# A change to a kernel

A Trainium2 kernel in Tile. Each change is traced through the code before it is run; then its result is given, and at the end why.

## The inputs

From the reference program:

~~~python
D_MODEL = 1024
BATCH = 1
SEQ = 128
DEPTH = 4
DEC_BATCH = 1
DEC_SEQ = 512
PAST_LEN = 128
GRID_W = 64
N_MIXERS = 4
N_REPEAT = DEPTH // N_MIXERS
HEAD_DIM = 64
N_HEADS = D_MODEL // HEAD_DIM
N_KV_HEADS = N_HEADS // 4
Q_BLOCK = 128
NA_WIN_ROWS = 8
NA_WIN_COLS = 16
NA_QCOLS = 16
NA_KCOLS = 32
SWA_WINDOW = 128
MLA_Q_LORA = 256
MLA_KV_LORA = 128
MLA_NOPE = 64
MLA_ROPE = 32
MLA_V = 64
FFN_HIDDEN = ((8 * D_MODEL + 3 * 256 - 1) // (3 * 256)) * 256
ROPE_THETA = 10000.0
EPS = 1e-6
NEG_INF = -1e30
kernel_name = 'hybrid_dit_prefix_context_step'
~~~

The reference program's inputs, by name, type and shape:

~~~text
x_prompt: float32 [1, 128, 1024]
x_sample: float32 [1, 512, 1024]
cache_na_k: float32 [1, 1, 128, 16, 64]
cache_na_v: float32 [1, 1, 128, 16, 64]
cache_swa_k: float32 [1, 1, 128, 4, 64]
cache_swa_v: float32 [1, 1, 128, 4, 64]
cache_mla_ckv: float32 [1, 1, 128, 128]
cache_mla_kpe: float32 [1, 1, 128, 32]
cache_gqa_k: float32 [1, 1, 128, 4, 64]
cache_gqa_v: float32 [1, 1, 128, 4, 64]
c: float32 [1, 1024]
c_ctx: float32 [1024]
norm1_g: float32 [4, 1024]
norm2_g: float32 [4, 1024]
w_mod: float32 [4, 1024, 6144]
b_mod: float32 [4, 6144]
na_w_qkv: float32 [1, 1024, 3072]
na_q_g: float32 [1, 64]
na_k_g: float32 [1, 64]
na_rpb: float32 [1, 16, 15, 31]
na_w_o: float32 [1, 1024, 1024]
swa_w_qkv: float32 [1, 1024, 1536]
swa_q_g: float32 [1, 64]
swa_k_g: float32 [1, 64]
swa_sink: float32 [1, 16]
swa_w_o: float32 [1, 1024, 1024]
mla_w_dq: float32 [1, 1024, 256]
mla_q_lora_g: float32 [1, 256]
mla_w_uq: float32 [1, 256, 1536]
mla_q_nope_g: float32 [1, 64]
mla_q_pe_g: float32 [1, 32]
mla_w_dkv: float32 [1, 1024, 160]
mla_kv_lora_g: float32 [1, 128]
mla_k_pe_g: float32 [1, 32]
mla_w_ukv: float32 [1, 128, 2048]
mla_k_nope_g: float32 [1, 64]
mla_w_o: float32 [1, 1024, 1024]
gqa_w_qkv: float32 [1, 1024, 1536]
gqa_q_g: float32 [1, 64]
gqa_k_g: float32 [1, 64]
gqa_w_o: float32 [1, 1024, 1024]
ffn_w_gate: float32 [4, 1024, 2816]
ffn_w_up: float32 [4, 1024, 2816]
ffn_w_down: float32 [4, 2816, 1024]
~~~

## The kernel

This version passes the check below. Parts that the changes do not touch are left out, as marked.

~~~python
import contextlib
import itertools
import numpy as np
import concourse.bass as bass
from concourse import mybir
F32 = mybir.dt.float32
F32R = mybir.dt.float32r
AF = mybir.ActivationFunctionType
ALU = mybir.AluOpType
AX = mybir.AxisListType
P = 128
D = 1024
ND = 8
NL = 512
NP = 128
T = 640
NTT = 5
DEPTH = 4
NH = 16
HD = 64
HID = 2816
NF = 22
EPS = 1e-6
NEG = -1e30
COLS = ((0, 320), (320, 640))
PERM64 = np.array([*range(0, 16), *range(32, 48), *range(16, 32), *range(48, 64)])
PERM32 = np.array([*range(0, 8), *range(16, 24), *range(8, 16), *range(24, 32)])
NAME = ("na", "swa", "mla", "gqa")
BLK = 512
SLOTS = 4
MORE = {"whi": 5, "wlo": 5, "sum": 4}
PAIRS = ((0, 3), (3, 6), (6, 9), (9, 11))
HALF = ND // 2
LAST, EDGE = 2, 2
MODW, BURST = 256, 4
LEADS = ((3, 2, 1), (3, 2, 1), None, (3.5, 2.25, 1))
AHEAD = 100
def _kp(w):
    n = w.shape[1]
    return w.reshape(-1, P, n).transpose(1, 0, 2)
def weight_plan():
    plan = []
    def add(key, k, n, fn):
        plan.append((key, k, n, fn))
    def head_cols(base, g, perm):
        return np.concatenate([base + (4 * g + i) * HD + perm for i in range(4)])
    def pick(name, cols):
        return lambda a: _kp(a[name][0])[:, :, cols]
    for L in range(DEPTH):
        if L == 2:
            def low(a):
                w = np.concatenate([a["mla_w_dq"][0], a["mla_w_dkv"][0]], axis=1)
                return _kp(w)[:, :, np.concatenate([np.arange(384), 384 + PERM32])]
# ... lines 54 to 60 left out
        else:
# ... lines 62 to 68 left out
            for g in range(4):
                if L or g:
                    add((L, "q", g), 8, 256, pick(name, head_cols(0, g, perm)))
                if L == 0 and g:
                    add((L, "k", g), 8, 256, pick(name, head_cols(1024, g, perm)))
                if L == 0:
                    add((L, "v", g), 8, 256, pick(name, 2048 + 256 * g + np.arange(256)))
        for d in range(ND):
            add((L, "wo", d), 8, P, pick(NAME[L] + "_w_o", np.arange(d * P, d * P + P)))
        for f in range(NF):
            for nm in ("gate", "up"):
                add((L, nm, f), 8, P,
                    lambda a, L=L, nm=nm, f=f: _kp(a["ffn_w_" + nm][L][:, f * P:(f + 1) * P]))
        for p, (i0, i1) in enumerate(PAIRS):
            for d in range(ND):
                rows = np.concatenate([np.arange(f * P, (f + 1) * P) for i in range(i0, i1) for f in (i, i + NF // 2)])
                add((L, "down", p, d), 2 * (i1 - i0), P,
                    lambda a, L=L, d=d, rows=rows: _kp(a["ffn_w_down"][L][rows, d * P:(d + 1) * P]))
    return plan
PLAN = weight_plan()
WIDX, NBLK = {}, 0
# ... lines 90 to 93 left out
COL = {"na_q": 0, "na_k": 1, "mla_qn": 2, "mla_kn": 3, "cq0": 4, "cq1": 5, "ckv": 6}
NCOL = 7
ROW_SPEC = [[("na_k_g", 64)],
# ... lines 97 to 100 left out
ROW, NROW = {}, [0]
# ... lines 102 to 106 left out
def rope_tables(half):
    quarter = half // 2
    inv = (np.float32(10000.0) ** (-np.arange(quarter, dtype=np.float32) / np.float32(quarter))).astype(np.float32)
    t = np.arange(NL)
    ang = np.concatenate([(t // 64).astype(np.float32)[:, None] * inv,
                          (t % 64).astype(np.float32)[:, None] * inv], axis=1)
    c = np.ones((T, half), np.float32)
    s = np.zeros((T, half), np.float32)
    c[:NL] = np.cos(ang)
    s[:NL] = np.sin(ang)
    tab = np.concatenate([c, c, -s, s], axis=1).astype(np.float32)
    return np.ascontiguousarray(tab.reshape(NTT, P, 4 * half).transpose(1, 0, 2))
# ... lines 119 to 132 left out
def swa_masks():
    q = np.arange(P)[:, None]
    k = np.arange(P)[None]
    left = np.where(k >= q, 0.0, NEG)
    right = np.where(k <= q, 0.0, NEG)
    z = np.zeros((P, P))
    return np.concatenate([z, left, z, right, z], axis=1).astype(np.float32)
def to_perm(a):
    return a.reshape(8, 8, 8, *a.shape[1:]).swapaxes(0, 1).reshape(a.shape)
def host_arrays(a):
# ... lines 143 to 152 left out
    def fm(x):
        return np.ascontiguousarray(x.T.reshape(ND, P, -1).transpose(1, 0, 2))
# ... lines 155 to 164 left out
    cols = [np.tile(a[n][0], 2) for n in ("na_q_g", "na_k_g", "mla_q_nope_g", "mla_k_nope_g")]
    cols += [a["mla_q_lora_g"][0, :P], a["mla_q_lora_g"][0, P:], a["mla_kv_lora_g"][0]]
    h["cols"] = np.ascontiguousarray(np.stack(cols, axis=1))
    for L in range(DEPTH):
# ... lines 169 to 189 left out
    def kdup(k, perm):
        kt = k[0, 0][:, :, perm].transpose(2, 1, 0)
        return np.ascontiguousarray(np.concatenate([kt, kt], axis=0))
# ... lines 193 to 202 left out
OUTS = {"y": (P, ND, T), "nk0": (P, 1024), "nv0": (P, 1024), "nk1": (P, 256), "nv1": (P, 256),
        "nckv": (P, 128), "nkpe": (P, 32), "nk3": (P, 256), "nv3": (P, 256)}
def host_results(r):
    y = r["y"].transpose(1, 0, 2).reshape(D, T).T
    inv64, inv32 = np.argsort(PERM64), np.argsort(PERM32)
    def heads(x, n, inv=None):
        x = x.reshape(P, n, HD)
        if inv is not None:
            x = x[:, :, inv]
        return np.ascontiguousarray(x[None, None])
    return (np.ascontiguousarray(y[NL:])[None], np.ascontiguousarray(y[:NL])[None],
            heads(r["nk0"], 16), heads(r["nv0"], 16), heads(r["nk1"], 4, inv64), heads(r["nv1"], 4),
            np.ascontiguousarray(r["nckv"][None, None]), np.ascontiguousarray(r["nkpe"][:, inv32][None, None]),
            heads(r["nk3"], 4, inv64), heads(r["nv3"], 4))
class Net:
    def __init__(self, nc, tc, a, o, depth=DEPTH):
        self.nc, self.tc, self.a, self.o, self.depth = nc, tc, a, o, depth
        self.flip, self.flop = 0, 0
        self.slots(None)
    def mm(self, out, lhsT, rhs, start, stop):
        self.nc.tensor.matmul(out, lhsT=lhsT, rhs=rhs, start=start, stop=stop, skip_group_check=True)
    def alt(self, out, in_, share=0.5):
        self.flip += share
        if self.flip >= 1:
            self.flip -= 1
            self.nc.scalar.copy(out, in_)
        else:
            self.nc.vector.tensor_copy(out, in_)
    def banks(self, kind):
        self.kind = {"ffn": {"big": (1, 6), "sm": (1, 2)}, "narrow": {"S": (1, 3), "tp": (1, 2), "sm": (1, 3)},
                     "wide": {"S": (2, 2), "tp": (1, 2), "sm": (1, 2)}}[kind]
        return self.tc.tile_pool(name=f"ps_{kind}", bufs=1, reuse_waits="tile", space=bass.MemoryType.PSUM)
    def ps(self, name="sm"):
        n, bufs = self.kind[name]
        return self.psum.tile([P, 512] if n == 1 else [P, 2, 512], F32, tag=name, name=name, bufs=bufs)
    def weights(self, key, part=None):
        i, k, n, per = WIDX[key]
        nc, out = self.nc, []
        for j, k0 in enumerate(range(0, k, per)):
            if part not in (None, j):
                continue
            w = (min(k0 + per, k) - k0) * n
            raw = self.slot("raw")
            nc.sync.dma_start(raw[:, :w], self.a["wall"][i + j, :, :w])
            self.flop += 0 if self.more else 1
            hi, lo = self.two(raw[:, :w], nc.gpsimd if self.flop >= 1 else nc.vector)
            self.flop -= self.flop >= 1
            out += [(hi[:, c:c + n], lo[:, c:c + n]) for c in range(0, w, n)]
        return out
    def two(self, raw, eng):
        hi, lo = (self.slot(n)[:, :raw.shape[1]] for n in ("whi", "wlo"))
        self.nc.scalar.copy(hi, raw)
        eng.tensor_tensor(lo, raw, hi.bitcast(F32), ALU.subtract)
        return hi, lo
    def slots(self, more):
        self.more = more
        self.free = {n: [f"{n}{i}" for i in range(SLOTS)] for n in ("raw", "whi", "wlo")}
        if more:
            for n, k in MORE.items():
                self.free[n] = self.free.get(n, []) + [f"{n}_{i}" for i in range(k)]
    def slot(self, name):
        tag = self.free[name].pop(0)
        self.free[name].append(tag)
        pool = self.more if "_" in tag else self.wp
        return pool.tile([P, BLK], F32 if name in ("raw", "sum") else F32R, tag=tag, name=name)
    def row(self, name):
        o, w = ROW[name]
        return self.rows[:, o:o + w]
    def load_rows(self, L, pool):
        self.rows = self.load("rows", [P, NROW[L]], self.a[f"rows{L}"], pool)
    def col(self, name):
        i = COL[name]
        return self.cols[:, i:i + 1]
    def run(self):
        nc, tc = self.nc, self.tc
        with tc.tile_pool(name="const", bufs=1, reuse_waits="tile") as self.cp, \
                tc.tile_pool(name="wp", bufs=1, reuse_waits="tile") as self.wp:
            self.constants()
            for L in range(self.depth):
                self.layer(L)
    def load(self, name, shape, src, pool=None, dt=F32):
        t = (pool or self.cp).tile(shape, dt, tag=name, name=name)
        self.nc.sync.dma_start(t, src)
        return t
    def constants(self):
        nc, a, cp = self.nc, self.a, self.cp
        cond = self.load("cond", [P, 2 * ND + 30], a["cond"])
        self.silu = nc.scalar.activation(cond, cond, AF.Silu)
        self.cond = cond
        self.x = cp.tile([P, ND, T], F32, tag="x", name="x")
        self.rstd = cp.tile([P, T], F32, tag="rstd", name="rstd")
        self.mods = {}
        self.mod_done = {}
        self.sq = {}
    def more_constants(self):
        nc, a, cp = self.nc, self.a, self.cp
        consts = self.load("consts", [P, 264], a["consts"])
        self.ident, self.ones, self.sel = consts[:, :P], consts[:, P:2 * P], consts[:, 2 * P:]
        self.bmod = self.load("bmod", [P, DEPTH, 48], a["bmod"])
        self.ng = self.load("ng", [P, DEPTH, 2, ND], a["ng"])
        self.cols = self.load("cols", [P, NCOL], a["cols"])
        self.eps = cp.tile([P, 1], F32, tag="eps", name="eps")
        nc.vector.memset(self.eps, EPS)
        nc.vector.tensor_scalar(self.col("na_q"), self.col("na_q"), HD ** -0.5, None, ALU.mult)
        nc.vector.scalar_tensor_tensor(self.col("mla_qn"), self.col("mla_qn"), 96 ** -0.5, self.col("mla_kn"),
                                       ALU.mult, ALU.mult)
    def mod_tiles(self, L):
        if L not in self.mods:
            self.mods[L] = (self.cp.tile([P, 48, 2], F32, tag="mod", name="mod", bufs=2),
                            self.cp.tile([P, 2, ND, 2], F32, tag="moda", name="moda", bufs=2))
        return self.mods[L]
    def mod_first(self, b, pool):
# ... lines 315 to 318 left out
        for k in range(ND):
            raw = pool.tile([P, 512], F32, tag="raw1", name="raw1", bufs=12)
# ... lines 321 to 323 left out
        ev = pool.tile([P, P], F32, tag="modev", name="modev", bufs=2)
# ... lines 325 to 327 left out
        def pick(x):
            return x.rearrange("p (s d) c -> p s d c", s=2)[:, :, 2 * b:2 * b + 2]
# ... lines 330 to 334 left out
    def mod_part(self, L, c0, pool):
# ... lines 336 to 347 left out
        ev = pool.tile([P, w], F32, tag="modev", name="modev")
# ... lines 349 to 351 left out
        for i in range(n):
            self.mm(tp[:, 8 * i:8 * i + 8], ev[:, i * P:(i + 1) * P], self.sel, True, True)
        for i in range(n):
            b = self.bmod[:, L, f0 + i:f0 + 4 * n:n].unsqueeze(2).to_broadcast([P, 4, 2])
            nc.vector.tensor_tensor(mod[:, f0 + i:f0 + 4 * n:n], tp[:, 8 * i:8 * i + 8].rearrange(
                "p (j c) -> p j c", j=4), b, ALU.add)
        for m, at in ((0, 8), (1, 32)):
            lo, hi = max(at, f0), min(at + ND, f0 + 4 * n)
            if lo < hi:
                g = self.ng[:, L, m, lo - at:hi - at].unsqueeze(2).to_broadcast([P, hi - lo, 2])
                nc.vector.scalar_tensor_tensor(moda[:, m, lo - at:hi - at], mod[:, lo:hi], 1.0, g, ALU.add, ALU.mult)
        yield
    def mod_load(self, pool):
        if self.mod_todo:
            L, c, k0 = self.mod_todo.pop(0)
            raws = []
            for k in range(k0, k0 + BURST):
                raws.append(pool.tile([P, 4 * MODW], F32, tag="rawm", name="rawm", bufs=BURST))
                self.nc.sync.dma_start(raws[-1], self.a["wmod"][L, k * P:(k + 1) * P, c:c + 4 * MODW])
            self.mod_raw.append(raws)
    def mod_parts(self, L, c0, c1, pool):
        self.mod_done[L] = c1
        cs = range(c0, c1, 4 * MODW)
        self.mod_todo, self.mod_raw = [(L, c, k0) for c in cs for k0 in range(0, ND, BURST)], []
        self.mod_load(pool)
        yield
        for c in cs:
            yield from self.mod_part(L, c, pool)
    def fill(self, n):
        for _ in range(n):
            while self.filler:
                try:
                    next(self.filler[0])
                    break
                except StopIteration:
                    self.filler.pop(0)
    def flush(self):
        while self.filler:
            self.fill(1)
    def mcol(self, L, i, d, c):
        return self.mods[L][0][:, 8 * i + d, c:c + 1]
    def stat(self, pool, d, halves=(0, 1), src=None):
        nc = self.nc
        c0, c1 = COLS[halves[0]][0], COLS[halves[-1]][1]
        if d not in self.sq:
            self.sq[d] = pool.tile([P, T], F32, tag="t", name="t", bufs=4)
        sq, acc = self.sq[d], self.sq[0]
        for s, s0, s1 in src or [(self.x[:, d, c0:c1], c0, c1)]:
            nc.scalar.activation(sq[:, s0:s1], s, AF.Square)
        if 0 < d < ND - 1:
            self.last = nc.vector.tensor_tensor(acc[:, c0:c1], acc[:, c0:c1], sq[:, c0:c1], ALU.add)
        elif d == ND - 1:
            out = [self.ps("big" if "big" in self.kind else "S")[:, :320] for _ in halves]
            for x, st, sp in ((acc, True, False), (sq, False, True)):
                for i, h in zip(halves, out):
                    self.mm(h, self.ones, x[:, COLS[i][0]:COLS[i][1]], st, sp)
            for i, h in zip(halves, out):
                r = self.rstd[:, COLS[i][0]:COLS[i][1]]
                if self.silu is None:
                    nc.scalar.activation(r, h, AF.Ln, bias=self.eps)
                else:
                    with self.tc.issue_after(self.silu.ins):
                        pre = nc.scalar.preload_act_table_set("natural_log_exp_and_others")
                    with self.tc.issue_after(pre.ins):
                        nc.scalar.activation(r, h, AF.Ln, bias=self.eps)
                    self.silu = None
                nc.scalar.activation(r, r, AF.Exp, scale=-0.5)
            if halves[-1]:
                self.sq = {}
    def new_act(self):
        hi = self.cp.tile([P, T], F32R, tag="hh", name="hh", bufs=ND)
        lo = self.cp.tile([P, T], F32R, tag="hl", name="hl", bufs=ND)
        return hi, lo
    def make_h(self, pool, L, n, ds=range(ND), src=None):
        nc = self.nc
        moda = self.mods[L][1]
        self.h = self.h if ds[0] else []
        for d in ds:
            hi, lo = self.new_act()
            u = pool.tile([P, T], F32, tag="u", name="u", bufs=2)
            for c, (c0, c1) in enumerate(((0, NL), (NL, T))):
                s = src[d] if src is not None and c == 0 else self.x[:, d, c0:c1]
                nc.vector.scalar_tensor_tensor(u[:, c0:c1], s, moda[:, n, d, c:c + 1], self.rstd[:, c0:c1],
                                               ALU.mult, ALU.mult)
            for c, (c0, c1) in enumerate(((0, NL), (NL, T))):
                nc.scalar.activation(hi[:, c0:c1], u[:, c0:c1], AF.Identity, bias=self.mcol(L, 3 * n, d, c))
            for c, (c0, c1) in enumerate(((0, NL), (NL, T))):
                nc.vector.scalar_tensor_tensor(lo[:, c0:c1], u[:, c0:c1], self.mcol(L, 3 * n, d, c),
                                               hi.bitcast(F32)[:, c0:c1], ALU.add, ALU.subtract)
            self.h.append((hi, lo))
    def mm3(self, out, x, w, start, stop):
        self.mm(out, x[0], w[0], start, False)
        self.mm(out, x[0], w[1], False, False)
        self.mm(out, x[1], w[0], False, stop)
    def proj_first(self, key, n, evac):
        acc = []
        while len(acc) < NTT:
            name = "S" if len(acc) < 3 else "tp"
            b = self.ps(name)
            acc += [b[:, :n]] if self.kind[name][0] == 1 else [b[:, i, :n] for i in range(2)]
        for k, w in enumerate(self.weights(key)):
            hh, hl = self.h[k]
            for t in range(NTT):
                ts = slice(t * P, (t + 1) * P)
                self.mm3(acc[t], (hh[:, ts], hl[:, ts]), w, k == 0, k == ND - 1)
        for t in range(NTT):
            evac(t, acc[t])
    def proj(self, key, n, evac):
        ws = self.weights(key)
        for t in range(NTT):
            ts = slice(t * P, (t + 1) * P)
            acc = self.ps()[:, :n]
            for k in range(ND):
                hh, hl = self.h[k]
                self.mm3(acc, (hh[:, ts], hl[:, ts]), ws[k], k == 0, k == ND - 1)
            evac(t, acc)
            yield
    def feat(self, halves, ws, acts, L, i, d):
        n = len(ws)
        for k, ((wh, wl), (ah, al)) in enumerate(zip(ws, acts)):
            for w, x, st, sp in ((wh, ah, k == 0, False), (wh, al, False, False), (wl, ah, False, k == n - 1)):
                for b, bank in halves.items():
                    self.mm(bank, w, x[:, COLS[b][0]:COLS[b][1]], st, sp)
        self.residual(L, i, d, halves)
    def halves_first(self, weights, acts, L, i, n, after, step=None):
        def one(bs, d, w):
            self.feat({b: self.ps("big")[:, :320] for b in bs}, w, acts, L, i, d)
            after(bs, d)
        for d in range(ND - n):
            one((0, 1), d, weights(d))
        ws = {d: weights(d) for d in range(ND - n, ND)}
        for b in range(2):
            for d, w in ws.items():
                one((b,), d, w)
                if b and step:
                    step(d)
        for d in range(ND - n if step else 0):
            step(d)
    def residual(self, L, i, d, halves):
        for b, p0, p1, c in ((0, 0, 320, 0), (1, 0, 192, 0), (1, 192, 320, 1)):
            if b in halves:
                xs = self.x[:, d, b * 320 + p0:b * 320 + p1]
                self.last = self.nc.vector.scalar_tensor_tensor(xs, halves[b][:, p0:p1], self.mcol(L, i, d, c), xs,
                                                                ALU.mult, ALU.add)
    def sub(self, eng, out, a, b):
        return eng.tensor_tensor(out, a, b, ALU.subtract)
    def scaled(self, pool, L, halves, d, raws):
        nc = self.nc
        if d not in raws:
            raws[d] = pool.tile([P, T], F32, tag="a", name="raw", bufs=12)
        c0, c1 = COLS[halves[0]][0], COLS[halves[-1]][1]
        for c, (s0, s1) in enumerate(((0, NL), (NL, T))):
            s0, s1 = max(s0, c0), min(s1, c1)
            if s0 < s1:
                y, x, g = raws[d][:, s0:s1], self.x[:, d, s0:s1], self.mods[L][1][:, 1, d, c:c + 1]
                if len(halves) == 2:
                    nc.gpsimd.tensor_scalar(y, x, g, None, ALU.mult)
                else:
                    nc.scalar.activation(y, x, AF.Copy, scale=g)
    def make_b(self, pool, L, B, raws):
        nc = self.nc
        lo, hi = slice(0, 320), slice(320, T)
        t3 = [pool.tile([P, 2, 320], F32, tag="a", name="raw", bufs=12) for _ in range(HALF // 2)]
        slots = [self.new_act() for _ in range(ND)]
        for tag, w in (("c", T), ("d", 320)):
            slots += [[pool.tile([P, w], F32R, tag=x + tag, name=x, bufs=HALF) for x in ("hh", "hl")] for _ in range(HALF)]
        shift = self.mods[L][0][:, 24:24 + ND]
        more = pool.tile([P, ND + HALF], F32, tag="more", name="more")
        self.sub(nc.gpsimd, more[:, :ND], shift[:, :, 1], shift[:, :, 0])
        self.sub(nc.gpsimd, more[:, ND:], shift[:, HALF:, 0], shift[:, :HALF, 0])
        done = []
        def two(name, slot, c, x, bias=None, eng=nc.vector):
            h, l = (y[:, c] for y in slots[slot])
            if bias is None:
                nc.scalar.copy(h, x)
                done.append(self.sub(eng, l, x, h.bitcast(F32)))
            else:
                nc.scalar.activation(h, x, AF.Identity, bias=bias)
                done.append(eng.scalar_tensor_tensor(l, x, bias, h.bitcast(F32), ALU.add, ALU.subtract))
            B.setdefault(name, []).append((h, l))
        def raw(d, c):
            with contextlib.ExitStack() as st:
                if len(done) >= 2:
                    st.enter_context(self.tc.issue_after(done[-2].ins))
                nc.vector.tensor_tensor(raws[d][:, c], raws[d][:, c], self.rstd[:, c], ALU.mult)
        for d in range(ND):
            raw(d, lo)
            two(("11", "21")[d // HALF], d, lo, raws[d][:, lo], shift[:, d, 0:1])
            yield
        for i in range(HALF):
            for d in (i, i + HALF):
                raw(d, hi)
                p, m = raws[d][:, NL:], more[:, d:d + 1]
                nc.scalar.activation(p, p, AF.Identity, bias=m)
            a, b, t = raws[i], raws[i + HALF], t3[i // 2][:, i % 2]
            self.sub(nc.vector, t, b[:, hi], a[:, hi])
            self.sub(nc.gpsimd, a[:, hi], a[:, hi], a[:, lo])
            two("T1", i, hi, a[:, hi])
        for i in range(HALF):
            a, b, t = raws[i], raws[i + HALF], t3[i // 2][:, i % 2]
            nc.vector.tensor_tensor(a[:, lo], t, a[:, lo], ALU.add)
            two("T2", ND + i, lo, a[:, lo], shift[:, i + HALF, 0:1])
            self.sub(nc.gpsimd, b[:, lo], b[:, lo], a[:, lo])
        for i in range(HALF):
            two("T3", ND + i, hi, t3[i // 2][:, i % 2], more[:, ND + i:ND + i + 1])
        for i in range(HALF):
            two("T4", ND + HALF + i, lo, raws[i + HALF][:, lo], eng=nc.gpsimd)
        for i in range(HALF):
            two("22", i + HALF, hi, raws[i + HALF][:, hi], shift[:, i + HALF, 0:1])
        yield
    def make_a(self, L, name, i):
# ... lines 563 to 574 left out
    def block(self, out, A, B, start, stop, eng=None):
        h, l = self.two(A, eng or self.nc.vector)
        for k, (xh, xl) in enumerate(B):
            c = slice(k * P, (k + 1) * P)
            self.mm(out, h[:, c], xh, start and k == 0, False)
            self.mm(out, h[:, c], xl, False, False)
            self.mm(out, l[:, c], xh, False, stop and k == len(B) - 1)
    def gate_up(self, fp, L, name, i, B, pair):
        nc = self.nc
        up = name == "up"
        A = self.make_a(L, name, i)
        eng = nc.vector if i else nc.gpsimd
        a, b, d = (self.ps("big")[:, :320] for _ in range(3))
        t = fp.tile([P, 3, 320], F32, tag="sv", name="sv", bufs=2)
        s1, v1, v2 = (t[:, m] for m in range(3))
        if not up:
            pair.extend(fp.tile([P, T], F32, tag="t", name="y", bufs=4) for _ in range(2))
        def add(out, x, y):
            nc.vector.tensor_tensor(out, x, y, ALU.add)
        def result(r, c, src, v=None):
            y = pair[r][:, 320 * c:320 * c + 320]
            if not up:
                if v is not None:
                    add(y, src, v)
                self.silu = nc.scalar.activation(y, src if v is None else y, AF.Silu)
            elif v is None:
                nc.vector.tensor_tensor(y, y, src, ALU.mult)
            else:
                add(v, src, v)
                nc.gpsimd.tensor_tensor(y, y, v, ALU.mult)
# ... lines 605 to 624 left out
        if up:
            for r in (1, 0):
                hi, lo = (fp.tile([P, T], F32R, tag="a", name=n, bufs=12) for n in ("ah", "al"))
# ... lines 628 to 631 left out
    def layer(self, L):
        nc, tc, a = self.nc, self.tc, self.a
        self.filler = []
        self.o_act = []
        with self.banks("narrow" if L < 2 else "wide") as self.psum:
            with tc.tile_pool(name=f"norm{L}", bufs=1, reuse_waits="tile") as sp:
                if L == 0:
                    self.first_norm(sp)
                else:
                    self.make_h(sp, L, 0)
            (Na, Swa, Mla, Gqa3)[L](self, L).run()
        with self.banks("ffn") as self.psum:
            self.rest(L)
    def first_norm(self, pool):
        nc, a = self.nc, self.a
        xperm = pool.tile([P, ND, NL], F32, tag="xperm", name="xperm")
        nc.sync.dma_start(self.x[:, :, NL:], a["x"][:, :, NL:])
        for d in range(0, ND, 2):
            nc.sync.dma_start(xperm[:, d:d + 2], a["xperm"][:, d:d + 2])
        self.more_constants()
        for d in range(ND):
            self.stat(pool, d, src=[(xperm[:, d], 0, NL), (self.x[:, d, NL:], NL, T)])
        for b in range(4):
            self.mod_first(b, pool)
            self.make_h(pool, 0, 0, range(2 * b, 2 * b + 2), [xperm[:, d] for d in range(ND)])
    def out_part(self, L, part):
        for d in range(ND):
            ws = self.weights((L, "wo", d), part)
            for b in range(2):
                self.feat({b: self.ps()[:, :320]}, ws, self.o_act[4 * part:4 * part + 4], L, 2, d)
                yield
    def rest(self, L):
        nc, tc, a = self.nc, self.tc, self.a
        with tc.tile_pool(name=f"ffn{L}", bufs=1, reuse_waits="tile") as fp:
            self.slots(fp)
            todo = 0
            if L + 1 < self.depth:
                c0 = self.mod_done.get(L + 1, 0)
                todo = (6144 - c0) // (4 * MODW) * (ND // BURST) + 1 - 2 * EDGE
                self.filler = [self.mod_parts(L + 1, c0, 6144, fp)]
            B, raws = {}, {}
            B_steps = self.make_b(fp, L, B, raws)
            def after_wo(b, d):
                self.stat(fp, d, b)
                self.scaled(fp, L, b, d, raws)
            def first_half(d):
                with tc.issue_after(self.last.ins):
                    next(B_steps)
            self.halves_first(lambda d: self.weights((L, "wo", d), 1), self.o_act[4:], L, 2, LAST,
                              after_wo, first_half)
            self.fill(EDGE)
            done = 0
            pairs = [[] for _ in range(NF // 2)]
            mats = [(n, i) for i in range(NF // 2) for n in ("gate", "up")]
            gens = {}
            def ahead(m):
                n, i = mats[m]
                gens[m] = self.gate_up(fp, L, n, i, B, pairs[i])
                next(gens[m])
            ahead(0)
            ahead(1)
            next(gens[0])
            next(gens[1])
            next(B_steps)
            for part, (i0, i1) in enumerate(PAIRS):
                if part:
                    ahead(2 * i0)
                for m in range(2 * i0, 2 * i1):
                    if m > 1:
                        next(gens[m])
                    next(gens[m])
                    if 0 < m < 2 * i1 - 1:
                        ahead(m + 1)
                    next(gens[m])
                    while done < todo * (m + 1) // len(mats):
                        self.fill(1)
                        done += 1
                acts = [x for p in pairs[i0:i1] for x in p]
                if part < len(PAIRS) - 1:
                    for d in range(ND):
                        ws = self.weights((L, "down", part, d))
                        self.feat({b: self.ps("big")[:, :320] for b in range(2)}, ws, acts, L, 5, d)
                else:
                    def after(b, d):
                        if L + 1 < self.depth:
                            self.stat(fp, d, b)
                        elif b[-1]:
                            nc.scalar.dma_start(self.o["y"][:, d], self.x[:, d])
                    self.halves_first(lambda d: self.weights((L, "down", part, d)), acts, L, 5, LAST, after)
            self.flush()
            self.slots(None)
class Attn:
    def __init__(self, net, L):
        self.net, self.L, self.nc = net, L, net.nc
        self.o, self.V, self.hd = {}, {}, {}
        self.sink = None
        self.jobs, self.events = [], {}
        self.fast = True
    def run(self):
        with self.net.tc.tile_pool(name=f"attn{self.L}", bufs=1, reuse_waits="tile") as self.ap:
            self.net.load_rows(self.L, self.ap)
            self.body()
    def job(self, gen, n, t0, t1):
        self.jobs.append([gen, n, t0, t1, 0])
    def at(self, t, fn, *args):
        self.events.setdefault(t, []).append((fn, args))
    def tick(self, t):
        for job in list(self.jobs):
            gen, n, t0, t1, _ = job
            while job in self.jobs and (t >= t1 or job[4] < n * (t - t0) / (t1 - t0)):
                job[4] += 1
                try:
                    next(gen)
                except StopIteration:
                    self.jobs.remove(job)
        for fn, args in self.events.pop(t, ()):
            fn(*args)
    def now(self, *gens):
        for g in gens:
            for _ in g:
                pass
    def units(self):
        self.fast = False
        for u in range(16):
            self.half_pair(u // 4, u // 2 % 2, u % 2)
        self.tick(16)
    def tile(self, shape, tag, bufs=1, dt=F32):
        return self.ap.tile(shape, dt, tag=tag, name=tag, bufs=bufs)
    def rms(self, ss, width, eps=None):
        nc = self.nc
        shape = list(ss.shape)
        t = self.tile([P, 3, 24], "rms", 2)
# ... lines 764 to 779 left out
    def ssq(self, src, groups):
        nc = self.nc
        n = src.shape[1]
        sq = self.tile([P, n], "sqh", 2)
        if self.fast:
            nc.scalar.activation(sq, src, AF.Square)
        else:
            nc.gpsimd.tensor_tensor(sq, src, src, ALU.mult)
        for out, c0, nh, w in groups:
            nc.vector.tensor_reduce(out, sq[:, c0:c0 + nh * w].rearrange("p (h e) -> p h e", h=nh), axis=AX.X,
                                    op=ALU.add)
    def times(self, x, s, nh, w, eng=None):
        n = x.shape[1]
        x4 = x.rearrange("p t (h e) -> p t h e", h=nh)
        (eng or self.nc.vector).tensor_tensor(x4, x4, s.unsqueeze(3).to_broadcast([P, n, nh, w]), ALU.mult)
    def rope_tab(self, tab, g, gx, half, scale, out):
        nc = self.nc
        n2 = 2 * half
        gs = self.tile([P, 2 * n2], "gs")
        nc.vector.tensor_scalar(gs[:, :n2], self.net.row(g), scale, None, ALU.mult)
        nc.vector.tensor_scalar(gs[:, n2:], self.net.row(gx), scale, None, ALU.mult)
        nc.vector.tensor_tensor(out, tab, gs.unsqueeze(1).to_broadcast([P, NTT, 2 * n2]), ALU.mult)
        return out[:, :, :n2], out[:, :, n2:]
    def rope(self, x, nh, half, tab):
        nc = self.nc
        A, B = tab
        w = 2 * half
        t2 = self.tile([P, NTT, nh * w], "ropet")
# ... lines 808 to 819 left out
    def stack(self, dst, rows, src, gain=None):
        r = slice(rows, rows + 64)
        self.split(dst[0:64], dst[64:128], src[r], None if gain is None else gain[r])
    def split(self, hi, lo, src, gain=None):
        nc = self.nc
        if gain is None:
            nc.scalar.copy(hi, src)
            nc.vector.tensor_tensor(lo, src, hi.bitcast(F32), ALU.subtract)
        else:
            nc.scalar.activation(hi, src, AF.Copy, scale=gain)
            nc.vector.scalar_tensor_tensor(lo, src, gain, hi.bitcast(F32), ALU.mult, ALU.subtract)
    def double(self, t, r, o):
        self.nc.sync.dma_start(t[o].bitcast(F32), t[r].bitcast(F32))
    def tr(self, out, in_):
        self.nc.tensor.transpose(out, in_, self.net.ident)
    def trs(self, x, c, n):
        out = self.tile([P, self.tiles * P], "trs", 2)[:, :n * P]
        for t0 in range(0, n, 4):
            t1 = min(t0 + 4, n)
            tp = self.net.ps("tp")
            for t in range(t0, t1):
                self.tr(tp[:, (t - t0) * P:(t - t0 + 1) * P], x[:, t, c])
            self.net.alt(out[:, t0 * P:t1 * P], tp[:, :(t1 - t0) * P])
        return out
    def softmax(self, s, w, bias=None, sink=None):
        nc = self.nc
        st = self.tile([P, 4], "st", 8)
        nm, den, rd, es = st[:, 0:1], st[:, 1:2], st[:, 2:3], st[:, 3:4]
        p = self.tile([P, w], "p", self.pbufs)
# ... lines 849 to 851 left out
        else:
# ... lines 853 to 855 left out
            nc.scalar.activation(p, p, AF.Exp, bias=nm, scale=-1.0, accum_out=den)
        if sink is not None:
            nc.scalar.activation(es, sink[0], AF.Exp, bias=nm)
            nc.vector.tensor_tensor(den, den, es, ALU.add)
# ... lines 860 to 862 left out
    def pv(self, out, lists):
        n = len(lists[0])
        for i in range(n):
            for e in range(2):
                v, pt, c = lists[e][i]
                o = out[64 * e:64 * e + 64]
                if len(pt.shape) == 3:
                    o = o.rearrange("p (a b) -> p a b", a=2)
                else:
                    o = o[:, c:c + pt.shape[1]]
                self.net.mm(o, v, pt, i == 0, i == n - 1)
    def prompt(self, h0, n, scores, values):
# ... lines 875 to 880 left out
        st = self.tile([P, 4, 4], "stp", 2)
        nm, den, rd, es = (st[:, i, :n] for i in range(4))
        nc.vector.tensor_reduce(nm, s.rearrange("p (a b) -> p a b", a=n), axis=AX.X, op=ALU.max, negate=True)
        sink = self.sink
        if sink is not None:
            nc.vector.tensor_tensor(nm, nm, sink[1][:, h0:h0 + n], ALU.min)
        p = self.tile([P, w], "pp")
        for i in range(n):
            nc.scalar.activation(p[:, i * P:(i + 1) * P], s[:, i * P:(i + 1) * P], AF.Exp, bias=nm[:, i:i + 1],
                                 accum_out=den[:, i:i + 1])
        if sink is not None:
            nc.vector.tensor_tensor(es, nm, sink[0][:, h0:h0 + n], ALU.add)
            nc.scalar.activation(es, es, AF.Exp)
# ... lines 894 to 901 left out
        pt = self.tile([P, w], "ptp")
# ... lines 903 to 909 left out
    def half_pair(self, g, pr, hf):
        net = self.net
        u = 4 * g + 2 * pr + hf
        vals = self.blocks(g, pr, hf, u)
        with net.tc.high_priority(offset=AHEAD):
            o = net.ps()[:, :256]
            self.pv(o, vals)
            self.put_o(self.o_tile(2 * g + pr), o, hf)
        if hf == 1:
            self.prompt_group(g, pr)
    def put_o(self, dst, o, hf):
        self.put(dst, slice(hf * 256, (hf + 1) * 256), o)
    def o_tile(self, pair):
        if pair not in self.o:
            if pair >= self.direct:
                self.o[pair] = self.net.new_act()
            elif self.L == 0:
                if not self.o:
                    self.opr = self.tile([P, self.direct, P], "opr")
                self.o[pair] = (self.net.x[:, pair, :NL], self.opr[:, pair])
            else:
                self.o[pair] = self.tile([P, T], "o", self.direct)
        return self.o[pair]
    def put(self, dst, c, src, view=lambda x: x):
        if isinstance(dst, tuple) and dst[0].dtype == F32R:
            hi, lo = (view(x[:, c]) for x in dst)
            self.split(hi, lo, src)
        elif isinstance(dst, tuple):
            self.net.alt(view(dst[0][:, c] if c.stop <= NL else dst[1]), src)
        else:
            self.net.alt(view(dst[:, c]), src)
    def o_split(self, pair):
        o = self.o[pair]
        hi, lo = self.net.new_act()
        if isinstance(o, tuple):
            self.split(hi[:, :NL], lo[:, :NL], o[0])
            self.split(hi[:, NL:], lo[:, NL:], o[1])
        else:
            self.split(hi, lo, o)
        self.o[pair] = (hi, lo)
    def acts(self, n):
        for p in range(len(self.net.o_act), n):
            if p < self.direct:
                self.o_split(p)
                yield
            self.net.o_act.append(self.o[p])
class Full(Attn):
    def blocks(self, g, pr, hf, u):
        net = self.net
        pt = self.tile([P, 20 * P], "pt", 2)
# ... lines 960 to 977 left out
class Mha:
    pbufs, direct, tiles = 4, 5, NTT
    def body(self):
        net, L = self.net, self.L
# ... lines 982 to 1002 left out
    def new_raw(self):
        return self.tile([P, NTT, 256], "qs", self.rawbufs)
    def proj_raw(self, u, g):
        x = self.new_raw()
        self.raw[u, g] = x
        yield from self.net.proj((self.L, u, g), 256, lambda t, acc: self.net.alt(x[:, t], acc))
    def norm_heads(self, x):
        ss = self.tile([P, NTT, 4], "ss", 3)
        for t in range(NTT):
            self.ssq(x[:, t], [(ss[:, t], 0, 4, 64)])
            yield
        self.rms(ss, HD)
        yield
        self.times(x, ss, 4, 64)
        yield
    def prep_q_pair(self, g, pr, gain):
        tl = self.trs(self.raw["q", g], slice(pr * P, (pr + 1) * P), NTT)
        for e in range(2):
            q = self.tile([P, T], "q", 4, F32R)
            yield
            self.stack(q, 64 * e, tl, gain)
            self.hd[4 * g + 2 * pr + e] = q
        yield
    def score(self, out, q, kh, kl):
        self.net.mm(out, q, kh, True, False)
        self.net.mm(out, q, kl, False, True)
    def prompt_group(self, g, pr):
        i0 = 2 * pr
        self.prompt(4 * g + i0, 2, lambda e, out: self.score(out, self.hd[4 * g + i0 + e][:, NL:],
                                                             *self.kp(g, i0 + e)),
                    lambda e: self.val(g, i0 + e, 5))
class Na(Mha, Attn):
    rawbufs, nsteps, pg, pp = 4, 15, 14, 5
    win = ((0, (0, 1)), (64, (6, 7)), (192, (7, 8)), (256, (2, 3)))
    def setup(self):
        self.Vs, self.K = {}, {}
    def load_x(self):
        for d in range(ND):
            self.nc.sync.dma_start(self.net.x[:, d, :NL], self.net.a["x"][:, d, :NL])
    def start(self):
        net, nc = self.net, self.nc
        q, k = self.new_raw(), self.new_raw()
        self.raw["q", 0], self.raw["k", 0] = q, k
        def evac(t, acc):
            nc.scalar.copy(q[:, t], acc[:, :256])
            nc.vector.tensor_copy(k[:, t], acc[:, 256:512])
        net.proj_first((0, "A"), 512, evac)
        for _ in self.proj_v(0):
            pass
    def next_products(self, g):
        return [self.proj_raw("q", g), self.proj_raw("k", g), self.proj_v(g)]
    def proj_v(self, g):
        nc, net = self.nc, self.net
        V = self.tile([P, 6, 256], "v", 2)
        self.V[g] = V
        nc.sync.dma_start(V[:, 4], net.a["cv0"][:, g * 256:(g + 1) * 256])
        yield from net.proj((0, "v", g), 256, lambda t, acc: net.alt(V[:, t if t < 4 else 5], acc))
        nc.scalar.dma_start(net.o["nv0"][:, g * 256:(g + 1) * 256], V[:, 5])
        vs = self.tile([P, 3, 256], "vs", 2)
        nc.scalar.copy(vs[0:64], V[64:128, 0:3])
        nc.vector.tensor_copy(vs[64:128], V[0:64, 1:4])
        self.Vs[g] = vs
    def val(self, g, i, s):
        c = slice(i * HD, (i + 1) * HD)
        return self.V[g][:, s, c] if s < 6 else self.Vs[g][:, s - 6, c]
    def prep_group(self, g):
        nc, net = self.nc, self.net
        q, k = self.raw["q", g], self.raw["k", g]
        yield from self.norm_heads(q)
        yield from self.norm_heads(k)
        ko = self.tile([P, 256], "kout")
        gr = net.row("na_k_g").unsqueeze(1).to_broadcast([P, 4, 64])
        nc.gpsimd.tensor_tensor(ko.rearrange("p (h e) -> p h e", h=4), k[:, 4].rearrange("p (h e) -> p h e", h=4), gr,
                                ALU.mult)
        nc.scalar.dma_start(net.o["nk0"][:, g * 256:(g + 1) * 256], ko)
    def kp(self, g, i):
        k = self.K[4 * g + i][0]
        return k[:, 0, NL:T], k[:, 1, NL:T]
    def prep_pair(self, g, pr):
# ... lines 1082 to 1084 left out
        for e in range(2):
            h = 4 * g + 2 * pr + e
            k = self.tile([P, 2, 768], "k", 4, F32R)
            r, o = slice(64 * e, 64 * e + 64), slice(64 - 64 * e, 128 - 64 * e)
            craw = self.tile([P, P], "craw", 2)
# ... lines 1090 to 1093 left out
            bias = self.tile([P, 3, 384], "bias", 2)
# ... lines 1095 to 1097 left out
    def blocks(self, g, pr, hf, u):
        net = self.net
        pt = self.tile([P, 2, 3, 256], "pt", 2)
# ... lines 1101 to 1117 left out
    def values(self, g, pr, e, hf, pt):
        i = 2 * pr + e
        out = [(self.val(g, i, 4), pt[:, 2], 0)]
        for jj in range(2):
            for u in range(2):
                out.append((self.val(g, i, self.win[2 * hf + jj][1][u]), pt[:, u, jj * P:(jj + 1) * P], jj * P))
        return out
    def put_o(self, dst, o, hf):
        def view(x):
            return x.rearrange("p (r c l) -> p c r l", r=8, c=8)[:, 4 * hf:4 * hf + 4]
        self.put(dst, slice(0, NL), o.rearrange("p (c r l) -> p c r l", c=4, r=8), view)
class Gqa(Mha):
    rawbufs, nsteps, pg, pp = 3, 5, 10, 3
    def setup(self):
        net, nc, L = self.net, self.nc, self.L
        rt = self.tile([P, NTT, 128], "ropet")
        nc.sync.dma_start(rt, net.a["rope64"])
        nm = NAME[L]
        self.ktab = self.rope_tab(rt, nm + "_k_g", nm + "_k_gx", 32, 1.0, self.new_raw()[:, :, :128])
        self.qtab = self.rope_tab(rt, nm + "_q_g", nm + "_q_gx", 32, HD ** -0.5, self.tile([P, NTT, 128], "qtab"))
    def start(self):
        net, nc, L = self.net, self.nc, self.L
        k, V = self.tile([P, NTT, 256], "ktok"), self.tile([P, 6, 256], "v")
        def evac(t, acc):
            nc.scalar.copy(k[:, t], acc[:, :256])
            nc.vector.tensor_copy(V[:, t if t < 4 else 5], acc[:, 256:512])
# ... lines 1144 to 1152 left out
    def next_products(self, g):
        return [self.proj_raw("q", g)]
    def val(self, g, i, s):
        return self.Vall[:, s, g * HD:(g + 1) * HD]
    def prep_group(self, g):
# ... lines 1158 to 1163 left out
        k = self.tile([P, 2, 768], "k", 2, F32R)
        c = slice((g // 2) * P, (g // 2) * P + P)
        r, o = slice(64 * e, 64 * e + 64), slice(64 - 64 * e, 128 - 64 * e)
        craw = self.tile([P, P], "craw")
# ... lines 1168 to 1176 left out
    def kp(self, g, i):
        return self.kg[g][:, 0, T:], self.kg[g][:, 1, T:]
    def prep_pair(self, g, pr):
        yield from self.prep_q_pair(g, pr, None)
class Swa(Gqa, Attn):
    def setup(self):
        super().setup()
        net = self.net
        r = net.row("swa_sink")
        neg = self.tile([P, 16], "nsink")
        self.nc.vector.tensor_scalar(neg, r, -1.0, None, ALU.mult)
        self.sink = (r, neg)
        self.mask = net.load("swamask", [P, 5 * P], net.a["swamask"], self.ap)
    def blocks(self, g, pr, hf, u):
        net, k = self.net, self.kg[g]
        pt = self.tile([P, 2, 4, 256], "pt", 2)
# ... lines 1193 to 1216 left out
    def values(self, g, pr, e, hf, pt):
        v = lambda s: self.val(g, 0, s)
        if hf == 0:
            return [(v(4), pt[:, 0], 0), (v(0), pt[:, 1], 0), (v(1), pt[:, 2], 0), (v(2), pt[:, 3, P:], P)]
        return [(v(4), pt[:, 3], 0), (v(1), pt[:, 0, :P], 0), (v(2), pt[:, 1], 0), (v(3), pt[:, 2], 0)]
class Gqa3(Gqa, Full):
    def scores(self, h, out, j, k0, k1):
        k = self.kg[h // 4]
        self.score(out, self.hd[h][:, j * P:(j + 1) * P], k[:, 0, k0:k1], k[:, 1, k0:k1])
class Mla(Full):
    pbufs, direct, tiles = 4, 0, 6
    def body(self):
        pool, net = self.ap, self.net
        self.kpe = self.tile([P, 768], "kpe", 1, F32R)
        self.cc = self.tile([P, 2, P], "ckvc", 1, F32R)
        self.qtab_tile = self.tile([P, NTT, 64], "qtab")
        self.eps = self.tile([P, 12], "eps")
        self.sv = self.tile([P, NTT], "sv")
        with net.tc.tile_pool(name="low", bufs=1, reuse_waits="tile") as self.ap:
            self.low_rank()
        with net.tc.tile_pool(name="heads", bufs=1, reuse_waits="tile") as self.ap:
            self.Q, self.ktok = {}, {}
            self.now(self.products_q(0), self.products_k(0))
            for g in range(4):
                self.job(self.prep_pair(g, 1), 6, 4 * g, 4 * g + 0.75)
                if g < 3:
# ... lines 1243 to 1246 left out
                    self.job(self.prep_pair(g + 1, 0), 6, 4 * g + 2.75, 4 * g + 3.5)
            self.at(10, lambda: self.now(self.acts(4)))
            self.job(net.out_part(2, 0), 16, 10, 16)
            self.first_group()
# ... lines 1251 to 1253 left out
    def low_rank(self):
        net, nc, a = self.net, self.nc, self.net.a
        rt = net.load("rope32", [P, NTT, 64], a["rope32"], self.ap)
        self.ktab = self.rope_tab(rt, "mla_k_pe_g", "mla_k_pe_gx", 16, 1.0, self.tile([P, NTT, 64], "ktab"))
        self.qtab = self.rope_tab(rt, "mla_q_pe_g", "mla_q_pe_gx", 16, 96 ** -0.5, self.qtab_tile)
        low = self.tile([P, NTT, 416], "low")
        net.proj_first((2, "A"), 416, lambda t, acc: net.alt(low[:, t], acc))
        self.cq = [self.low_t(low, i * P, f"cq{i}") for i in range(2)]
        self.ckv = self.low_t(low, 256, "ckv")
        craw = net.load("craw", [P, P], a["ckvT"], self.ap)
        self.split(self.cc[:, 0], self.cc[:, 1], craw)
        ss = self.tile([P, 3, NTT], "ss3")
# ... lines 1266 to 1276 left out
        kv = self.tile([P, P], "kvout")
# ... lines 1278 to 1285 left out
        kp4 = self.tile([P, NTT, P], "kp4")
        nc.vector.tensor_copy(kp4.rearrange("p t (a b) -> p t a b", a=4),
                              kpe.unsqueeze(2).to_broadcast([P, NTT, 4, 32]))
        raw = self.tile([P, 768], "kper")
# ... lines 1290 to 1296 left out
    def low_t(self, low, c, gain):
        hi, lo = self.net.new_act()
        for t0, t1 in ((0, 4), (4, 5)):
            tp = self.net.ps("tp")[:, :(t1 - t0) * P]
            for t in range(t0, t1):
                self.tr(tp[:, (t - t0) * P:(t - t0 + 1) * P], low[:, t, c:c + P])
            self.split(hi[:, t0 * P:t1 * P], lo[:, t0 * P:t1 * P], tp, self.net.col(gain))
        return hi, lo
    def acc(self, g, i):
        b = self.net.ps(("sm", "S", "tp")[i % 3] if g == 0 else "sm")
        return b[:, 0] if len(b.shape) == 3 else b
    def products_q(self, g):
        net = self.net
        q = self.tile([P, NTT, 384], "qs", 2)
        ws = net.weights((2, "uq", g))
        for t in range(NTT):
            ts = slice(t * P, (t + 1) * P)
            acc = self.acc(g, t)[:, :384]
            for i in range(2):
                net.mm3(acc, (self.cq[i][0][:, ts], self.cq[i][1][:, ts]), ws[i], i == 0, i == 1)
            net.alt(q[:, t], acc)
            yield
        self.Q[g] = q
    def products_k(self, g):
        net, nc = self.net, self.nc
        k = self.tile([P, 6, 256], "ktok")
        V = self.tile([P, 6, 256], "v", 2)
        ws = net.weights((2, "ukv", g))
        for t in range(6):
            acc = self.acc(g, t + 5)
# ... lines 1327 to 1339 left out
    def val(self, g, i, s):
        return self.V[g][:, s, i * HD:(i + 1) * HD]
    def prep_group(self, g):
        net, nc = self.net, self.nc
        q, k = self.Q[g], self.ktok[g]
        ss = self.tile([P, 2, NTT, 4], "ss", 2)
# ... lines 1346 to 1348 left out
        sk = self.tile([P, 6, 4], "sk", 2)
# ... lines 1350 to 1364 left out
        pe = self.tile([P, 2, T], "pes", 1, F32R)
# ... lines 1366 to 1368 left out
    def first_group(self):
        net, nc = self.net, self.nc
        q, k = self.Q[0], self.ktok[0]
        ss, sk = self.tile([P, 2, NTT, 4], "ss", 2), self.tile([P, 6, 4], "sk", 2)
# ... lines 1373 to 1378 left out
        for e in range(2):
            x = self.tile([P, T], "qn", 3, F32R)
# ... lines 1381 to 1385 left out
        pe2 = self.tile([P, NTT, P], "pe2")
# ... lines 1387 to 1394 left out
        for e in range(2):
            z = self.tile([P, T], "qpe", 2, F32R)
# ... lines 1397 to 1399 left out
        for e in range(2):
            r, o = slice(64 * e, 64 * e + 64), slice(64 - 64 * e, 128 - 64 * e)
            y = self.tile([P, 2, 768], "k", 2, F32R)
# ... lines 1403 to 1411 left out
        self.pe = self.tile([P, 2, T], "pes", 1, F32R)
        self.split(self.pe[:, 0], self.pe[:, 1], self.trs(q, slice(256, 384), NTT))
    def spread(self, dst, src):
        for b in range(4):
            self.nc.sync.dma_start(dst[32 * b:32 * b + 32].bitcast(F32), src[:, b // 2].bitcast(F32))
    def prep_pair(self, g, pr):
# ... lines 1418 to 1422 left out
        for e in range(2):
            x = self.tile([P, T], "qn", 3, F32R)
            self.stack(x, 64 * e, tl, net.col("mla_qn"))
            z = self.tile([P, T], "qpe", 2, F32R)
# ... lines 1427 to 1432 left out
        for e in range(2):
            r, o = slice(64 * e, 64 * e + 64), slice(64 - 64 * e, 128 - 64 * e)
            y = self.tile([P, 2, 768], "k", 2, F32R)
# ... lines 1436 to 1439 left out
    def score(self, out, q, k, qpe, kpe):
        net = self.net
        net.mm(out, q, k[:, 0], True, False)
        net.mm(out, q, k[:, 1], False, False)
        net.mm(out, qpe, kpe, False, True)
    def scores(self, h, out, j, k0, k1):
        q, k, qpe = self.hd[h]
        c = slice(j * P, (j + 1) * P)
        self.score(out, q[:, c], k[:, :, k0:k1], qpe[:, c], self.kpe[:, k0:k1])
    def prompt_group(self, g, pr):
        def scores(e, out):
            q, k, qpe = self.hd[4 * g + 2 * pr + e]
            self.score(out, q[:, NL:], k[:, :, T:], qpe[:, NL:], self.kpe[:, T:])
        self.prompt(4 * g + 2 * pr, 2, scores, lambda e: self.val(g, 2 * pr + e, 5))
def build(h, depth=DEPTH):
    import concourse.bacc as bacc
    import concourse.tile as tile
    nc = bacc.Bacc("TRN2", target_bir_lowering=False, num_devices=1, dynamic_dma_scratch_size=1024)
    a = {k: nc.dram_tensor("in_" + k, v.shape, F32, kind="ExternalInput").ap() for k, v in h.items()}
    o = {k: nc.dram_tensor("out_" + k, s, F32, kind="ExternalOutput").ap() for k, s in OUTS.items()}
    with tile.TileContext(nc, schedule_with_timeline_sim=True) as tc:
        Net(nc, tc, a, o, depth).run()
    return nc
def kernel(**inputs):
    from concourse.bass_utils import run_bass_kernel_spmd
    h = host_arrays({k: np.asarray(v) for k, v in inputs.items()})
    nc = build(h)
    r = run_bass_kernel_spmd(nc, [{"in_" + k: v for k, v in h.items()}], core_ids=[0])
    got = r.results[0]
    return host_results({k: np.asarray(got["out_" + k]) for k in OUTS})
~~~

## The check

Each version is built for the chip and then run in the instruction-level simulator with its race detector on. The run must end, and the outputs must be finite and agree with the reference within bounds. A version can fail by a data race, a semaphore race, a deadlock, NaN or inf, wrong values, a read of memory that it has not written, or a refusal by the build. The simulator fills memory that was never written with NaN and refuses most reads of bytes that still belong to an earlier tile. Tile gives a tile its slot at its first write; tiles of one tag take their slots in the order in which the code first writes them, while other ready work may be reordered; a deadlock over slots is found when the kernel is built. The race detector takes semaphore waits and drains, with what follows from them, as order. Queue order serves between TensorE's matmuls and transposes, except in the row-tile case below; on another engine it does not order a compute instruction's write after an earlier compute instruction's read, whatever the distance. It also counts as data races, when nothing orders them, two engines on one PSUM bank and 32-partition quadrant, reads included; two matmuls from different row tiles of one tiling mode into one bank and quadrant; and two Pool instructions in which different Q7 cores both read or both write the same 16 partitions, the cores being counted from each operand's start partition. A wait on an engine's compute instruction covers its earlier compute instructions. Most reads of SBUF or PSUM bytes last written under another tensor's name are refused, padding included.

## Change 1, to the kernel above

~~~diff
--- before.py
+++ after.py
@@ -483,9 +483,9 @@
         for b in range(2):
             for d, w in ws.items():
                 one((b,), d, w)
-                if b and step:
+                if b and step and d >= HALF:
                     step(d)
-        for d in range(ND - n if step else 0):
+        for d in range(HALF if step else 0):
             step(d)
     def residual(self, L, i, d, halves):
         for b, p0, p1, c in ((0, 0, 320, 0), (1, 0, 192, 0), (1, 192, 320, 1)):
@@ -677,7 +677,7 @@
             def first_half(d):
                 with tc.issue_after(self.last.ins):
                     next(B_steps)
-            self.halves_first(lambda d: self.weights((L, "wo", d), 1), self.o_act[4:], L, 2, LAST,
+            self.halves_first(lambda d: self.weights((L, "wo", d), 1), self.o_act[4:], L, 2, ND,
                               after_wo, first_half)
             self.fill(EDGE)
             done = 0
~~~

### Trace

1. The diff, hunk by hunk.
 - `halves_first`: `step(d)` runs in the second-half pass only for `d >= HALF`, and the trailing loop is `range(HALF)` instead of `range(ND - n)`. This moves the points where `make_b` advances (tags `hh`, `hl`, `a`).
 - `rest`: the `wo` call passes `ND` for n instead of `LAST`. All eight d are now split into halves. It touches tags `raw`, `whi`, `wlo`, `big`, `t` and `a`.
 - No shape or pool size changes.

2. Step count. Before: d = 6, 7 within b = 1, then six more, so 8. Now: d = 4, 5, 6, 7 within b = 1, then d = 0..3, so 8 again. `make_b` yields eight times in its first loop and a ninth time at its end, which `next(B_steps)` in `rest` takes. The counts agree. The down call has `step=None`, so `range(0)` stands there and nothing changes.

3. Weights. With n = 8, `range(ND - n)` is empty and `ws = {d: weights(d) ...}` loads all eight blocks before any product. Do they fit? `slots(fp)` gives 4 + 5 = 9 tags each for `whi` and `wlo`. Part 1 is one block per d: `w` is at most BLK = 512 columns, hence four k-tiles of 128. Eight live blocks fit in nine. `raw` has 4 tags, but each raw tile is finished once `two` has read it. No loop arises here.

4. Tag `a`, bufs 12. `scaled` makes eight tiles in the first-half pass. `t3` adds two, making 10. Its single-half branch uses `nc.scalar.activation(y, x, AF.Copy, scale=g)` on SBUF operands, which is legal. Half 0 covers 0:320. Half 1 covers 320:512 and 512:640. The ranges are complete.

5. Tags `hh` and `hl`, bufs 8. The four early `make_b` steps write slots 0 to 3. `o_act[0:4]` was last read by part 0 in the attention, so four slots come free independently of `o_act[4:]`. That placement is consistent with moving only four steps forward.

6. Tag `t`, bufs 4, in `stat`: `if d not in self.sq: self.sq[d] = pool.tile(... tag="t" ... bufs=4)`. Before the change, d = 0..5 squared both halves in one visit. Only `sq[0]` (the accumulator), `sq[6]` and `sq[7]` had to survive between passes, which is three tiles of four.
 Now pass b = 0 visits d = 0..7 and writes columns 0:320 of `sq[0]`..`sq[7]`. Pass b = 1 finds them all in `self.sq`, because the reset `if halves[-1]: self.sq = {}` fires only at half 1 of d = 7. It writes columns 320:640 of the same eight tiles. Each tile therefore has an accessor in pass 1.

7. Slots by hand. `sq[0]`, `sq[1]`, `sq[2]` and `sq[3]` take the four slots. `sq[4]`, first written by the Square of pass 0, needs one of them released. A release follows all accessors of a tile. `sq[1]` is next accessed by `nc.scalar.activation(sq[:, s0:s1], s, AF.Square)` at half 1, d = 1. `sq[2]` and `sq[3]` are alike, and `sq[0]` lasts to the end.

8. Could the scheduler run half 1 of d = 1 ahead and so free a slot? That Square reads `self.x[:, 1, 320:640]` after the residual, which reads a `big` bank filled by the half-1 product of d = 1. Tiles of `big` are first written in code order. Between the pass-0 products and any half-1 product stands the bank from `stat` at d = 7: `out = [self.ps("big")...]`, first written by `self.mm(h, self.ones, x[:, ...], st, sp)` with x = acc.
 That matmul reads `acc[:, 0:320]` after the adds for d = 1..6, including d = 4, so it needs `sq[4]`. The loop is: `sq[4]` waits for a release of `sq[1]`, `sq[2]` or `sq[3]`; each waits for a half-1 `big` tile; that waits for the statistics bank; that waits for `sq[4]`. Six `big` buffers do not help, since first-write order binds whatever the number free.

9. Remaining: partial reads of `sq` stay within the written halves, and `rstd` low columns are traced before the `make_b` steps. The omitted parts of `gate_up` and `make_a` come later in code order and cannot release these tiles.

10. Weighing: data flow and arithmetic are intact, and no race is introduced by the printed lines. The slot cycle on tag `t` arises in layer 0's `rest` on every schedule and is met while building. The forecast is a deadlock.

Verdict before the run: it deadlocks (chance of passing: 4 in 100).

### Result

The version deadlocked.

~~~text
DeadlockException: Deadlock detected!
Tile raw_5235 (needed by I-5236, InstDMACopy from kernel.py::568) is waiting for a slot of tag 'raw1' of pool 'wp' (bufs=1); all of that tag's slots are held by raw_5197.
Tile raw_5239 (needed by I-5240, InstDMACopy from kernel.py::568) is waiting for a slot of tag 'raw3' of pool 'wp' (bufs=1); all of that tag's slots are held by raw_5201.
Tile t_4878 (needed by I-4879, InstActivation from kernel.py::400) is waiting for a slot of tag 't' (without tag= or offset=, a tile's tag is its name) of pool 'ffn0' (bufs=4); all of that tag's slots are held by t_4803, t_4821, t_4840, t_4859.
Tile whi_5429 (needed by I-5431, InstTensorCopy from kernel.py::254) is waiting for a slot of tag 'whi_2' of pool 'ffn0' (bufs=1); all of that tag's slots are held by whi_4779.
Tile whi_5377 (needed by I-5379, InstTensorCopy from kernel.py::254) is waiting for a slot of tag 'whi3' of pool 'wp' (bufs=1); all of that tag's slots are held by whi_4761.
Tile whi_5270 (needed by I-5272, InstTensorCopy from kernel.py::254) is waiting for a slot of tag 'whi1' of pool 'wp' (bufs=1); all of that tag's slots are held by whi_4749.
Tile whi_5393 (needed by I-5395, InstTensorCopy from kernel.py::254) is waiting for a slot of tag 'whi_0' of pool 'ffn0' (bufs=1); all of that tag's slots are held by whi_4767.
Tile whi_5410 (needed by I-5412, InstTensorCopy from kernel.py::254) is waiting for a slot of tag 'whi_1' of pool 'ffn0' (bufs=1); all of that tag's slots are held by whi_4773.
Tile raw_5514 (needed by I-5515, InstDMACopy from kernel.py::568) is waiting for a slot of tag 'raw0' of pool 'wp' (bufs=1); all of that tag's slots are held by raw_5233.
Tile whi_5447 (needed by I-5449, InstTensorCopy from kernel.py::254) is waiting for a slot of tag 'whi_3' of pool 'ffn0' (bufs=1); all of that tag's slots are held by whi_4785.
[cut]
~~~

## Why change 1 failed

Another version passed the same check. Against the failing version:

~~~diff
--- before.py
+++ after.py
@@ -393,7 +393,7 @@
     def stat(self, pool, d, halves=(0, 1), src=None):
         nc = self.nc
         c0, c1 = COLS[halves[0]][0], COLS[halves[-1]][1]
-        if d not in self.sq:
+        if d or 0 not in self.sq:
             self.sq[d] = pool.tile([P, T], F32, tag="t", name="t", bufs=4)
         sq, acc = self.sq[d], self.sq[0]
         for s, s0, s1 in src or [(self.x[:, d, c0:c1], c0, c1)]:
~~~

The argument `n` of the `wo` call goes from `LAST` (2) to `ND` (8), so `halves_first` visits all eight d for half 0 and then all eight for half 1. `stat` keeps one tile per d through `if d not in self.sq`, under tag `t` with `bufs=4`, and accesses it again in the second pass. The first four tiles fill the slots: the message lists t_4803, t_4821, t_4840 and t_4859 as holders and t_4878 as waiting, likely `sq[4]`.

A holder such as `sq[1]` is released only after its half-1 Square, which needs a half-1 `big` bank. Tiles of one tag are first written in code order. Before that bank stands the one statistics bank of half 0, whose first matmul reads `acc` after the adds for d = 1 to 6, hence after `sq[4]`. That closes the cycle. The `raw` and `whi` waits are likely downstream.

The repair, `if d or 0 not in self.sq:`, makes a fresh tile on each visit with d > 0, so only `sq[0]` spans the passes. It cures the cycle. With `LAST`, three tiles spanned the passes: d = 0, 6 and 7. The deciding rules are Tile's slot rule given with the check and the code's `bufs=4`.

On a chip. The build stops while the instructions are being ordered, so no program exists and nothing reaches a chip.

The trace in hindsight. The forecast was right, and by the right cause. Steps 6 to 8 decided it: eight `sq` tiles live across the passes against four slots, then the route through the statistics bank that rules out an early half-1 Square. The message agrees on pool `ffn0`, tag `t` and four holders. Step 5 rests on left-out lines: where layer 0 runs part 0 of `wo` and in what order attention takes the `hh` slots is not printed, so "four slots come free" was partly a guess. The passing version keeps the new step order and all eight preloaded weights, which settles the doubts of steps 2, 3 and 5 for the simulator.

To carry over. When a loop over tiles is split into two full passes, count the tiles that the second pass accesses again against the tag's `bufs`, and check whether any second-pass access can run before the first pass's final result under first-write order.
